# A change to a kernel

A Trainium2 kernel in raw Bass. Each change is traced through the code before it is run; then its result is given, and at the end why.

## The inputs

From the reference program:

~~~python
D_MODEL = 1024
BATCH = 1
SEQ = 512
DEPTH = 1
N_MEM = 256
MLA_HEADS = 8
QK_NOPE = 64
QK_ROPE = 32
V_HEAD = 64
Q_LORA = 384
KV_LORA = 256
MLA_WIDTH = MLA_HEADS * V_HEAD
SSM_WIDTH = 512
SSM_GROUP = 16
SSM_GROUPS = SSM_WIDTH // SSM_GROUP
SSM_STATE = 64
DT_MIN = 1e-3
DT_MAX = 1e-1
MIX_WIDTH = MLA_WIDTH + SSM_WIDTH
IN_WIDTH = Q_LORA + KV_LORA + QK_ROPE + SSM_WIDTH
X_HEADS = 4
X_HEAD_DIM = D_MODEL // X_HEADS
N_KEYS = 128
N_EXPERTS = N_KEYS * N_KEYS
PEER_HEADS = 8
PEER_TOPK = 16
D_KEY = 256
HALF_KEY = D_KEY // 2
Q_BLOCK = 128
TOK_BLOCK = 128
ROPE_THETA = 10000.0
LN_EPS = 1e-5
RMS_EPS = 1e-6
ALPHA = (2 * DEPTH) ** 0.25
BETA = (8 * DEPTH) ** -0.25
kernel_name = "hybrid_mla_s5_peer_deepnorm_layer"
~~~

The reference program's inputs, by name, type and shape:

~~~text
x: float32 [1, 512, 1024]
mem: float32 [1, 256, 1024]
positions: int32 [1, 512]
w_in: float32 [1, 1024, 1184]
g_cq: float32 [1, 384]
w_uq: float32 [1, 384, 768]
g_ckv: float32 [1, 256]
w_ukv: float32 [1, 256, 1024]
lam_re: float32 [1, 32, 64]
lam_im: float32 [1, 32, 64]
log_dt: float32 [1, 32]
b_re: float32 [1, 32, 64, 16]
b_im: float32 [1, 32, 64, 16]
c_re: float32 [1, 32, 16, 64]
c_im: float32 [1, 32, 16, 64]
d_skip: float32 [1, 32, 16]
w_glu: float32 [1, 512, 512]
b_glu: float32 [1, 512]
g_mla_out: float32 [1, 512]
g_ssm_out: float32 [1, 512]
w_out: float32 [1, 1024, 1024]
ln1_g: float32 [1, 1024]
ln1_b: float32 [1, 1024]
xq: float32 [1, 1024, 1024]
xk: float32 [1, 1024, 1024]
xv: float32 [1, 1024, 1024]
xo: float32 [1, 1024, 1024]
ln2_g: float32 [1, 1024]
ln2_b: float32 [1, 1024]
w_query: float32 [1, 1024, 2048]
sub_keys1: float32 [1, 128, 128]
sub_keys2: float32 [1, 128, 128]
u_tab: float32 [1, 16384, 1024]
v_tab: float32 [1, 16384, 1024]
ln3_g: float32 [1, 1024]
ln3_b: float32 [1, 1024]
~~~

## The kernel

This version passes the check below. Parts that the changes do not touch are left out, as marked.

~~~python
import math
from contextlib import ExitStack
import numpy as np
import concourse.bass as bass
from concourse import mybir
F32 = mybir.dt.float32
U32 = mybir.dt.uint32
I32 = mybir.dt.int32
ALU = mybir.AluOpType
ACT = mybir.ActivationFunctionType
AX = mybir.AxisListType
P = 128
D = 1024
T = 512
TC = 256
NC = T // TC
TB = TC // P
NTB = T // P
KD = D // P
M_MEM = 256
MB = M_MEM // P
H = 8
NOPE, ROPE, VH = 64, 32, 64
DQ = NOPE + ROPE
QL, KVL, SW = 384, 256, 512
XH = 4
G, NS, GC = 32, 64, 16
JT = G // 2
PH, NK, TOPK = 8, 128, 16
HK = PH * TOPK
ALPHA = 2.0 ** 0.25
MAGIC = 12582912.0
# ... lines 33 to 36 left out
PI_IN = 3.1415925
GELU_C = math.sqrt(2.0 / math.pi)
RB = 5
YBANK = 5
OB = 6
SLOTS = 4
SLOT = 2048
PW = 256
NSL = 8
DB = 4
CW = 6 * P + 32 + 16 + 1
def shape_constants():
# ... lines 49 to 60 left out
    c[0:32, 512:640] = np.tile(np.eye(32), (1, 4))
    c[0:32, 640:768] = np.tile(rot[0:32, 0:32], (1, 4))
# ... lines 63 to 67 left out
def bc(ap, axis, n):
    a = ap.unsqueeze(axis)
    shape = list(a.shape)
    shape[axis] = n
    return a.to_broadcast(shape)
# ... lines 73 to 123 left out
        for tb in range(TB):
            jobs += [(("ks", c, tb, g), "act") for g in range(4)]
    return jobs
JOBS = jobs_of_pe()
NUM = {name: n for n, (name, _) in enumerate(JOBS)}
EMPTIED = {}
# ... lines 130 to 150 left out
PIECES = weight_pieces()
PNUM = {p[0]: n for n, p in enumerate(PIECES)}
LANDED = {}
# ... lines 154 to 157 left out
def peer_items():
    out = [("u", 0, n) for n in range(HK // NSL)] + [("w", 0)]
    out += [("uv", 1, n) for n in range(2 * HK // NSL)] + [("w", 1), ("o", 0)]
    return out + [("v", 1, n) for n in range(HK // NSL)] + [("o", 1)]
# ... lines 162 to 180 left out
ITEMS = peer_items()
TICKS = chain_ticks()
LEFT_OVER = 6
def items_at_ticks():
    whole = sum(w for _, w in TICKS)
    n = len(ITEMS) - LEFT_OVER
    at, served, out = 0.0, 0, {}
    for key, w in TICKS:
        at += w
        upto = int(n * at / whole + 1e-6)
        out[key] = ITEMS[served:upto]
        served = upto
    return out, ITEMS[served:]
AT_TICK, LAST_ITEMS = items_at_ticks()
UNIT0 = {("u", 0): 0, ("uv", 1): 16, ("v", 1): 48, ("u", 2): 64, ("uv", 3): 80, ("v", 3): 112}
def build(nc, a, consts, out, stop=None):
    ctx = ExitStack()
    with ctx:
        def sb(name, cols, dt=F32, rows=P):
            return ctx.enter_context(nc.sbuf_tensor(name, [rows, cols], dt))
        def sem(name):
            return ctx.enter_context(nc.semaphore(name))
        ring = sb("weight_ring", SLOTS * SLOT)
        xcur_t = sb("xcur", NTB * D)
# ... lines 205 to 221 left out
        diag_t = sb("diag", 2 * DB * P)
        peer_t = sb("peer_small", 3 * 2 * HK + 3 * 2 * NSL)
# ... lines 224 to 228 left out
        ident = cst[:, 0:128]
# ... lines 230 to 237 left out
        xcur = xcur_t[:, :].rearrange("p (t d) -> p t d", t=NTB)
# ... lines 239 to 242 left out
        V = v_t[:, :].rearrange("p (t n) -> p t n", t=NTB)
# ... lines 244 to 246 left out
        BT = BT_t[:, :].rearrange("p (i c m) -> p i c m", i=2, c=4)
        CT = CT_t[:, :].rearrange("p (i j h) -> p i j h", i=2, j=JT)
# ... lines 249 to 265 left out
        PT = scratch[:, 3328:4352].rearrange("p (k t) -> p k t", k=NTB)
# ... lines 267 to 299 left out
        rowbuf = [rowbuf_t[:, D * s:D * (s + 1)] for s in range(NSL)]
        diag = diag_t[:, :].rearrange("p (q s m) -> p q s m", q=2, s=DB)
        hbuf = peer_t[:, 0:256].rearrange("p (q n) -> p q n", q=2)
        wbuf = peer_t[:, 256:512].rearrange("p (q n) -> p q n", q=2)
        gel = peer_t[:, 512:768].rearrange("p (q n) -> p q n", q=2)
        h8 = peer_t[:, 768:784].rearrange("p (q n) -> p q n", q=2)
        w8 = peer_t[:, 784:800].rearrange("p (q n) -> p q n", q=2)
# ... lines 307 to 316 left out
        psum = ctx.enter_context(nc.psum_tensor("banks", [P, 8, 512], F32))
        def bank_of(name):
            return psum[:, NUM[name] % RB, :]
# ... lines 320 to 332 left out
        dve_c = sem("dve_chain")
# ... lines 334 to 368 left out
        row_land = [sem("row_land%d" % i) for i in range(NSL)]
        u_done = sem("u_done")
        v_done = sem("v_done")
        stage_ok = sem("stage_ok")
        dots_ok = sem("dots_ok")
        w8_ok = sem("w8_ok")
        h_ok = sem("h_ok")
        h_act = sem("h_act")
        w_ok = sem("w_ok")
        diag_ok = sem("diag_ok")
        peer_out = sem("peer_out")
# ... lines 380 to 382 left out
        def wslot(name):
            n = PNUM[name]
            _, _, k, cols_, _ = PIECES[n]
            at = n % SLOTS * SLOT
            return ring[:, at:at + k * cols_].rearrange("p (k n) -> p k n", k=k)
        def wait_piece(eng, name):
            eng.wait_ge(w_land[PNUM[name] % SLOTS], LANDED[name])
            return wslot(name)
        def wait_emptied(eng, name):
            eng.wait_ge(emptied[JOBS[NUM[name]][1]], EMPTIED[name])
        def wait_job(eng, name):
            eng.wait_ge(pe_done, NUM[name] + 1)
        deep = {n: a[n][0].rearrange("(k p) n -> p k n", p=P) for n in ("w_in", "w_out", "w_query", "xq", "xk", "xv", "xo", "w_glu")}
        def piece_transfers(name):
# ... lines 397 to 409 left out
        def _(sp):
            def load_x(c):
                if c:
                    wait_job(sp, ("mem", 15))
                sp.dma_start(xcur[:, c * TB:(c + 1) * TB, :],
                             a["x"][0, c * TC:(c + 1) * TC, :].rearrange("(t p) d -> p t d", p=P)).then_inc(x_land, 16)
            def load_piece(n):
                name = PIECES[n][0]
                if n >= SLOTS:
                    wait_job(sp, PIECES[n - SLOTS][1])
                for dst, src in piece_transfers(name):
                    sp.dma_start(dst, src).then_inc(w_land[n % SLOTS], 16)
            sp.dma_start(cst[:, :], consts).then_inc(c_land, 16)
            sp.dma_start(rows[0:16, :], a["lam_re"][0].rearrange("(j g) q -> j (g q)", g=2)).then_inc(par_land, 16)
# ... lines 424 to 426 left out
            for name, n in (("g_ckv", 2), ("g_cq", 3), ("d_skip", 4), ("b_glu", 4), ("g_mla_out", 4), ("g_ssm_out", 4)):
                src = a[name][0].rearrange("g h -> (g h)") if name == "d_skip" else a[name][0]
                sp.dma_start(rows[at:at + n, :], src.rearrange("(c p) -> c p", p=P)).then_inc(par_land, 16)
                at += n
            load_x(0)
# ... lines 432 to 446 left out
            for tb in range(NTB):
                sp.wait_ge(fin_ok, tb + 1)
                sp.dma_start(out[0, tb * P:(tb + 1) * P, :], xcur[:, tb, :]).then_inc(out_land, 16)
            sp.wait_ge(out_land, 16 * NTB)
        def server(serve):
            left = [key for key, _ in TICKS]
            def tick(*key):
                if key in AT_TICK:
                    assert left.pop(0) == key, key
                    for item in AT_TICK[key]:
                        serve(*item)
            return tick
        @block.tensor
        def _(pe):
            order = iter(JOBS)
            def bank(name):
                assert next(order)[0] == name
                n = NUM[name]
                if n >= RB:
                    wait_emptied(pe, JOBS[n - RB][0])
                return psum[:, n % RB, :]
            def product(outp, pairs):
                for i, (l, r) in enumerate(pairs):
                    last = pe.matmul(outp, l, r, start=(i == 0), stop=(i == len(pairs) - 1))
                return last
            def add_rows(base, first, p, slots, i=0):
                for d, s in enumerate(slots):
                    pe.wait_ge(row_land[s], i * 16 + 16 * (base + 1))
                    row = rowbuf[s]
                    st = first and d == 0
                    pe.matmul(psum[:, OB, :], diag[:, p, d, :], row[:, 0:512], start=st, stop=False, skip_group_check=True)
                    pe.matmul(psum[:, OB + 1, :], diag[:, p, d, :], row[:, 512:D], start=st, stop=False,
                              skip_group_check=True).then_inc(v_done, 1)
            def serve_at(kind, tb, n, p, i=0):
                if kind not in ("uv", "v"):
                    return
                base = UNIT0[(kind, tb)] + n
                if kind == "uv":
                    if n == 0 and type(i) is int and tb > 1:
                        pe.wait_ge(peer_out, tb - 1)
                    pe.wait_ge(diag_ok, i + (HK * (tb - 1) // DB + n + 1))
                    add_rows(base, n == 0 and type(i) is int, p, (1, 3, 5, 7), i)
                elif kind == "v":
                    if n == 0 and type(i) is int:
                        pe.wait_ge(peer_out, tb)
                    for half in range(2):
                        pe.wait_ge(diag_ok, i * 2 + (HK * tb // DB + 2 * n + half + 1))
                        add_rows(base, n == 0 and type(i) is int and half == 0, half, range(4 * half, 4 * half + 4), i)
            def serve(kind, tb, n=0):
                serve_at(kind, tb, n, n % 2)
            tick = server(serve)
            def transposed(name, c, ready):
                for k in range(KD):
                    b = bank((name, c, k))
                    if k == 0:
                        ready()
                    for tb in range(TB):
                        last = pe.transpose(b[:, tb * P:(tb + 1) * P], xcur[:, c * TB + tb, k * P:(k + 1) * P], ident)
                    last.then_inc(pe_done, 1)
                    if k in (3, 7):
                        tick(name, c, k)
            def channels(name, w, j, act_in, depth):
                b = bank(name)
                product(b[:, 0:TC], [(w[:, k, j * P:(j + 1) * P], act_in(k)) for k in range(depth)]).then_inc(pe_done, 1)
            pe.wait_ge(c_land, 16)
            for c in range(NC):
                if c == 0:
                    pe.wait_ge(rows_ok, 1)
                    pe.transpose(bank(("cols",))[:, 0:69], rows[0:69, :], ident[0:69, 0:69]).then_inc(pe_done, 1)
                transposed("xT", c, lambda: pe.wait_ge(x_land, 16 * (c + 1)))
                if c == 0:
# ... lines 518 to 553 left out
                pe.matmul(b[:, 0:TC], rep, kraw[0:ROPE, :], start=True, stop=True)
                pe.matmul(b[:, TC:2 * TC], reprot, kraw[0:ROPE, :], start=True, stop=True).then_inc(pe_done, 1)
                if c == 0:
                    pe.wait_ge(bt_ok, 1)
# ... lines 558 to 593 left out
                def bu(j):
                    b = bank(("bu", c, j))
                    q, r = j // 4, j % 4
                    for i in range(2):
                        last = pe.matmul(b[:, i * TC:(i + 1) * TC], BT[32 * r:32 * r + 32, i, q, :],
                                         uT[32 * r:32 * r + 32, q, :], start=True, stop=True)
                    last.then_inc(pe_done, 1)
                def score(i):
                    h, qb = i // TB, i % TB
                    keys = (c * TB + qb + 1) * P
                    b = bank(("sc", c, i))
                    pe.matmul(b[:, 0:keys], qT[0:DQ, h, qb * P:(qb + 1) * P], kT[0:DQ, h, 0:keys],
                              start=True, stop=True).then_inc(pe_done, 1)
                def mem_kv(i):
                    b = bank(("mem", i))
                    w = wait_piece(pe, ("xk" if i < 8 else "xv", 0, i % 8 // 2))
                    if i < 8:
                        pairs = [(w[:, k, (i % 2) * P:(i % 2 + 1) * P], memT[:, k, :]) for k in range(KD)]
                    else:
                        pairs = [(memT[:, k, (i % 2) * P:(i % 2 + 1) * P], w[:, k, :]) for k in range(KD)]
                    product(b[:, 0:PW], pairs).then_inc(pe_done, 1)
# ... lines 615 to 631 left out
                def state_out(j):
                    q, r = j // 4, j % 4
                    yb = psum[:, YBANK, (q % 2) * TC:(q % 2 + 1) * TC]
                    pe.wait_ge(st_ok, c * JT + j + 1)
                    if r == 0 and 4 * c + q >= 1:
                        pe.wait_ge(y_ok, 4 * c + q)
                    product(yb[32 * r:32 * r + 32, :],
                            [(CT[:, i, j, :], sS[:, j % 2, i, :]) for i in range(2)]).then_inc(y_mm, 1)
# ... lines 640 to 691 left out
                def xscore(i):
                    h, tb = i // TB, i % TB
                    b = bank(("xs", c, i))
                    product(b[:, 0:M_MEM], [(qTx[:, 2 * h + dc, tb * P:(tb + 1) * P], kTx[:, 2 * h + dc, :]) for dc in range(2)]).then_inc(pe_done, 1)
                def xbehind(i):
                    b = bank(("xPT", c, i))
                    pe.wait_ge(xpn, c * XH * TB + i + 1)
                    for mb in range(MB):
                        last = pe.transpose(b[:, mb * P:(mb + 1) * P], Px[:, i % 2, mb * P:(mb + 1) * P], ident)
                    last.then_inc(pe_done, 1)
                    if i % TB == TB - 1:
                        h = i // TB
                        wait_emptied(pe, ("xPT", c, i))
                        for dc in range(2):
                            b = bank(("ox", c, h, dc))
                            product(b[:, 0:TC], [(vx[:, mb, (2 * h + dc) * P:(2 * h + dc + 1) * P], PTx[:, h % 2, mb, :]) for mb in range(MB)]).then_inc(pe_done, 1)
# ... lines 708 to 716 left out
                for n in range(4):
                    w = wait_piece(pe, ("xo", c, n))
                    for tb in range(TB):
                        b = bank(("xo", c, n, tb))
                        product(b[:, 0:PW], [(oTx[:, k, tb * P:(tb + 1) * P], w[:, k, :]) for k in range(KD)]).then_inc(pe_done, 1)
                    tick("xo", c, n)
                for tb in range(TB):
                    tick("ln2", c, tb)
                transposed("x2T", c, lambda: pe.wait_ge(ln_ok, 2 * TB * c + 2 * TB))
                wait_emptied(pe, ("x2T", c, KD - 1))
                for n in range(16):
                    if n % 2 == 0:
                        w = wait_piece(pe, ("wq", c, n // 2))
                    channels(("qq", c, n), w, n % 2, x_of, KD)
                    tick("qq", c, n)
                wait_emptied(pe, ("qq", c, 15))
                for tb in range(TB):
                    for g in range(4):
# ... lines 735 to 752 left out
        def _(act):
            chain = [0]
            def step(ins):
                ins.then_inc(act_c, 1)
                chain[0] += 1
                act.wait_ge(act_c, chain[0])
            order = iter([n for n, e in JOBS if e == "act"])
            def take(name, ops):
                assert next(order) == name, name
                wait_job(act, name)
                ops(bank_of(name)).then_inc(emptied["act"], 1)
            def take_exp(name, out_, scale, bias, total, signal, count):
                assert next(order) == name, name
                wait_job(act, name)
                b = bank_of(name)
                act.activation(out_, b[:, 0:out_.shape[1]], ACT.Exp, bias=bias, scale=scale, accum_out=total).then_inc(signal, 1)
                act.wait_ge(signal, count)
                act.sem_inc(emptied["act"], 1)
            def copy(dst, src):
                return act.copy(dst, src)
            devs = [0]
            def deviation():
                devs[0] += 1
                act.wait_ge(var_ok, devs[0])
                act.activation(std[:, 0:1], mv[:, 1:2], ACT.Sqrt, bias=kc[:, 1:2]).then_inc(std_ok, 1)
            loads = [0]
            def load_ln(g, b, after):
                if after:
                    act.wait_ge(ln_ok, after)
                act.dma_start(lngb[:, 0:D], a[g][0:1, :].to_broadcast([P, D])).then_inc(ln_land, 16)
                act.dma_start(lngb[:, D:2 * D], a[b][0:1, :].to_broadcast([P, D])).then_inc(ln_land, 16)
            def make_diag(batch, q, i, per, weights):
                if not isinstance(i, int) or batch >= 2:
                    act.wait_ge(v_done, i * (DB * per) + DB * (batch - 1))
                for d in range(DB):
                    last = act.mul(diag[:, q, d, :], ident, weights[:, d:d + 1])
                last.then_inc(diag_ok, 1)
            def serve(kind, tb, n=0):
                if kind == "w":
                    act.wait_ge(h_ok, tb + 1)
                    act.activation(gel[:, tb % 2, :], gel[:, tb % 2, :], ACT.Tanh, scale=GELU_C).then_inc(h_act, 1)
                elif kind == "uv":
                    if n == 0:
                        act.wait_ge(w_ok, tb)
                    make_diag(HK * (tb - 1) // DB + n, n % 2, 0, 1, wbuf[:, (tb - 1) % 2, DB * n:DB * (n + 1)])
                elif kind == "v":
                    if n == 0:
                        act.wait_ge(w_ok, tb + 1)
                    for half in range(2):
                        at = NSL * n + DB * half
                        make_diag(HK * tb // DB + 2 * n + half, half, 0, 2, wbuf[:, tb % 2, at:at + DB])
            staged = [0]
            def serve_loop(kind, tb, units):
                w0 = staged[0]
                wide, vt = (DB, tb - 1) if kind == "uv" else (NSL, tb)
                with act.Fori(1, units // 2) as m:
                    i = m * 2
                    for p in range(2):
                        act.copy(w8[:, p, 0:wide], wbuf[:, vt % 2, bass.ds(i * wide + wide * p, wide)]).then_inc(w8_ok, 1)
                        act.wait_ge(w8_ok, i + (w0 - 2 + p + 1))
                        for half in range(wide // DB):
                            q = p if kind == "uv" else half
                            make_diag(HK * vt // DB + wide // DB * p + half, q, i, wide // DB,
                                      w8[:, p, DB * half:DB * half + DB])
                staged[0] += units - 2
            tick = server(serve)
            load_ln("ln1_g", "ln1_b", 0)
# ... lines 820 to 827 left out
            step(act.activation(absr, red, ACT.Abs))
            act.activation(cosr, absr, ACT.Sin, scale=-1.0, bias=kc[:, 2:3]).then_inc(par_act, 1)
            act.wait_ge(par_dve, 4)
            f = ang[:, 0:512]
            act.activation(trig_t[:, 512:1024], f, ACT.Sin, scale=6.283185).then_inc(trig_ok, 1)
            step(act.activation(ang[:, 512:1024], f, ACT.Abs))
            act.activation(trig_t[:, 0:512], ang[:, 512:1024], ACT.Sin, scale=-6.283185, bias=kc[:, 2:3]).then_inc(trig_ok, 1)
            act.wait_ge(par_dve, 5)
            f = ang[:, 1024:1536]
            act.activation(ropeS, f, ACT.Sin).then_inc(trig_ok, 1)
            step(act.activation(ang[:, 1536:2048], f, ACT.Abs))
            act.activation(ropeC, ang[:, 1536:2048], ACT.Sin, scale=-1.0, bias=kc[:, 2:3]).then_inc(trig_ok, 1)
            for c in range(NC):
                tok = slice(c * TC, (c + 1) * TC)
                def transposed(name):
                    for k in range(KD):
                        take((name, c, k), lambda b: copy(actT[:, k, :], b[:, 0:TC]))
                        if k in (3, 7):
                            tick(name, c, k)
                if c:
                    wait_job(act, ("qq", c - 1, 15))
                transposed("xT")
                if c == 0:
# ... lines 851 to 863 left out
                    def ops(b):
                        act.activation(sq5[:, n, :], b[:, 0:TC], ACT.Square).then_inc(sq_ok, 1)
                        return copy(cT[:, n, :], b[:, 0:TC])
# ... lines 867 to 873 left out
                def ops(b):
                    act.activation(rms[:, 0:TC], b[:, 0:TC], ACT.Sqrt, scale=1.0 / KVL, bias=kc[:, 0:1])
                    return act.activation(rms[:, TC:2 * TC], b[:, TC:2 * TC], ACT.Sqrt, scale=1.0 / QL, bias=kc[:, 0:1])
# ... lines 877 to 882 left out
                    def ops(b):
                        copy(qT[0:NOPE, 2 * i, :], b[0:NOPE, 0:TC])
                        return copy(qT[0:NOPE, 2 * i + 1, :], b[NOPE:2 * NOPE, 0:TC])
# ... lines 886 to 888 left out
                    def ops(b):
                        copy(kT[0:NOPE, 2 * i, tok], b[0:NOPE, 0:TC])
                        return copy(kT[0:NOPE, 2 * i + 1, tok], b[NOPE:2 * NOPE, 0:TC])
# ... lines 892 to 896 left out
                def exps(i):
                    keys = (c * TB + i % TB + 1) * P
                    act.wait_ge(smax, c * JT + i + 1)
                    if i == 0:
                        act.wait_ge(q_ok, 2 * (c + 1))
                    if i >= 2:
                        wait_job(act, ("PT", c, i - 2))
                    take_exp(("sc", c, i), Pq[:, i % 2, 0:keys], DQ ** -0.5, nmax[:, i % 2:i % 2 + 1],
                             rsum[:, i % 2:i % 2 + 1], pexp, c * JT + i + 1)
# ... lines 906 to 930 left out
                act.wait_ge(gl_dve, 4 * c + 2)
                act.activation(g1, g1, ACT.Tanh, scale=GELU_C).then_inc(gl_act, 1)
                wait_emptied(act, ("pv", c, H - 1))
                wait_job(act, ("pv", c, H - 1))
# ... lines 935 to 943 left out
                act.wait_ge(gl_dve, 4 * c + 4)
                act.activation(g1, g2, ACT.Square, scale=0.5).then_inc(sqm, 1)
                for n in range(4):
                    last = act.mul(yT[:, n, :], g2[:, n * TC:(n + 1) * TC], kcol[:, 4 + n:5 + n])
# ... lines 948 to 960 left out
                def xexps(i):
                    act.wait_ge(xsmax, c * XH * TB + i + 1)
                    if i >= 2:
                        wait_job(act, ("xPT", c, i - 2))
                    take_exp(("xs", c, i), Px[:, i % 2, :], 1.0 / 16, nmax[:, 2 + i % 2:3 + i % 2],
                             rsum[:, 2 + i % 2:3 + i % 2], xexp, c * XH * TB + i + 1)
# ... lines 967 to 1014 left out
        def _(pool):
            chain = [0]
            def step(ins):
                ins.then_inc(pool_c, 1)
                chain[0] += 1
                pool.wait_ge(pool_c, chain[0])
            def gather(s, table, index):
                pool.indirect_dma_start(rowbuf[s], None, a[table][0], bass.IndirectOffsetOnAxis(index, 0)).then_inc(row_land[s], 16)
            def wait_buffer(kind, tb, n, s, i, dyn):
                d, v = pool.wait_ge, None
                if kind == "u":
                    if n == 0 and not dyn:
                        if tb:
                            pool.wait_ge(v_done, HK * tb - NSL + s + 1)
                    else:
                        pool.wait_ge(u_done, i * NSL + (HK * tb + NSL * (n - 1) + s + 1))
                elif kind == "uv":
                    if n == 0 and not dyn:
                        pool.wait_ge(u_done, HK * tb - NSL + s + 1)
                    elif s % 2 == 0:
                        pool.wait_ge(u_done, i * 4 + (HK * tb + 4 * (n - 1) + s // 2 + 1))
                    else:
                        pool.wait_ge(v_done, i * 4 + (HK * (tb - 1) + 4 * (n - 1) + s // 2 + 1))
                else:
                    if n == 0 and not dyn:
                        if s % 2 == 0:
                            pool.wait_ge(u_done, HK * (tb + 1) - 4 + s // 2 + 1)
                        else:
                            pool.wait_ge(v_done, HK * tb - 4 + s // 2 + 1)
                    else:
                        pool.wait_ge(v_done, i * NSL + (HK * tb + NSL * (n - 1) + s + 1))
            def serve(kind, tb, n=0):
                if kind in ("w", "o"):
                    return
                if n == 0 and kind != "v":
                    pool.wait_ge(route_ok, tb + 1)
                for s in range(NSL):
                    wait_buffer(kind, tb, n, s, 0, False)
                    if kind == "uv":
                        t_, hk = (tb, 4 * n + s // 2) if s % 2 == 0 else (tb - 1, 4 * n + s // 2)
                    else:
                        t_, hk = tb, NSL * n + s
                    table = "v_tab" if kind == "v" or (kind == "uv" and s % 2) else "u_tab"
                    gather(s, table, ids_t[:, t_ * HK + hk:t_ * HK + hk + 1])
            tick = server(serve)
            stages = [0]
            def serve_loop(kind, tb, units):
                base = stages[0]
                with pool.Fori(1, units // 2) as m:
                    i = m * 2
                    for p in range(2):
                        if kind == "uv":
                            st = idstage[:, p, :].rearrange("p (n e) -> p n e", e=2)
                            pool.tensor_copy(st[:, :, 0], ids_t[:, bass.ds(i * 4 + (tb * HK + 4 * p), 4)])
                            pool.tensor_copy(st[:, :, 1], ids_t[:, bass.ds(i * 4 + ((tb - 1) * HK + 4 * p), 4)]).then_inc(stage_ok, 1)
                        else:
                            pool.tensor_copy(idstage[:, p, :], ids_t[:, bass.ds(i * NSL + (tb * HK + NSL * p), NSL)]).then_inc(stage_ok, 1)
                        pool.wait_ge(stage_ok, i + (base - 2 + p + 1))
                        for s in range(NSL):
                            wait_buffer(kind, tb, p, s, i, True)
                            pool.nop(nofuse=True)
                            gather(s, "v_tab" if kind == "v" or (kind == "uv" and s % 2) else "u_tab", idstage[:, p, s:s + 1])
                stages[0] += units - 2
# ... lines 1078 to 1083 left out
            def scale_x(c, name):
                for k in (3, 7):
                    if k == 7:
                        wait_job(pool, (name, c, KD - 1))
                        for tb in range(TB):
                            pool.tensor_scalar(xcur[:, c * TB + tb, :], xcur[:, c * TB + tb, :], ALPHA, 0.0, ALU.mult, ALU.add).then_inc(xscaled, 1)
                    tick(name, c, k)
            for c in range(NC):
# ... lines 1092 to 1143 left out
        def _(dve):
            chain = [0]
            def mark(ins):
                ins.then_inc(dve_c, 1)
                chain[0] += 1
            def settle():
                dve.wait_ge(dve_c, chain[0])
            def step(ins):
                mark(ins)
                settle()
            order = iter([n for n, e in JOBS if e == "dve"])
            def open_job(name):
                assert next(order) == name, name
                wait_job(dve, name)
                return bank_of(name)
# ... lines 1159 to 1169 left out
                dve.wait_ge(ln_land, ln_value)
                step(dve.tensor_tensor(z, z, lngb[:, 0:D], ALU.mult))
                dve.tensor_tensor(z, z, lngb[:, D:2 * D], ALU.add).then_inc(signal, 1)
            def dot(s, tb, base, i, dst):
                dve.wait_ge(row_land[s], i * 16 + 16 * (base + 1))
                dve.tensor_tensor_reduce(out=rowbuf[s], in0=rowbuf[s], in1=xcur[:, tb, :], scale=1.0, scalar=0.0,
                                         op0=ALU.mult, op1=ALU.add, accum_out=dst).then_inc(u_done, 1)
            def serve(kind, tb, n=0):
                if kind == "w":
                    dve.wait_ge(u_done, HK * (tb + 1))
                    h_, g_, w_ = hbuf[:, tb % 2, :], gel[:, tb % 2, :], wbuf[:, tb % 2, :]
                    step(dve.tensor_tensor(g_, h_, h_, ALU.mult))
                    step(dve.tensor_scalar(g_, g_, 0.044715, 1.0, ALU.mult, ALU.add))
                    dve.tensor_tensor(g_, g_, h_, ALU.mult).then_inc(h_ok, 1)
                    step(dve.tensor_scalar(h_, h_, 0.5, None, ALU.mult))
                    dve.wait_ge(h_act, tb + 1)
                    step(dve.scalar_tensor_tensor(out=g_, in0=g_, scalar=1.0, in1=h_, op0=ALU.add, op1=ALU.mult))
                    dve.tensor_tensor(w_, g_, gates_t[:, tb * HK:(tb + 1) * HK], ALU.mult).then_inc(w_ok, 1)
                    return
                if kind == "o":
                    dve.wait_ge(v_done, HK * (tb + 1))
                    z2 = xcur[:, tb, :].rearrange("p (i n) -> p i n", i=2)
                    dve.scalar_tensor_tensor(out=z2, in0=z2, scalar=ALPHA, in1=psum[:, OB:OB + 2, :],
                                             op0=ALU.mult, op1=ALU.add).then_inc(peer_out, 1)
                    return
                base = UNIT0[(kind, tb)] + n
                if kind == "u":
                    for s in range(NSL):
                        hk = NSL * n + s
                        dot(s, tb, base, 0, hbuf[:, tb % 2, hk:hk + 1])
                elif kind == "uv":
                    for s in range(0, NSL, 2):
                        hk = 4 * n + s // 2
                        dot(s, tb, base, 0, hbuf[:, tb % 2, hk:hk + 1])
            tick = server(serve)
            stored = [0]
            def serve_loop(kind, tb, units):
                if kind == "v":
                    return
                s0, base = stored[0], UNIT0[(kind, tb)]
                n_dots = NSL if kind == "u" else 4
                with dve.Fori(1, units // 2) as m:
                    i = m * 2
                    for p in range(2):
                        for d in range(n_dots):
                            dot(d if kind == "u" else 2 * d, tb, base + p, i, h8[:, p, d:d + 1])
                        dve.wait_ge(u_done, i * n_dots + (HK * tb + n_dots * (p + 1)))
                        dve.tensor_copy(hbuf[:, tb % 2, bass.ds(i * n_dots + n_dots * p, n_dots)], h8[:, p, 0:n_dots]).then_inc(dots_ok, 1)
                        dve.wait_ge(dots_ok, i + (s0 - 2 + p + 1))
                stored[0] += units - 2
            li, dtl, dt, mag, cosr, sinr, absr, a1, red = par[1:10]
            lr = par[0]
            k_, th, t0, t1, nr, ni, den, fre, fim, rden, rt, rhi, rlo = par[10:23]
# ... lines 1223 to 1233 left out
            dve.tensor_tensor(a1, lr, dt, ALU.mult).then_inc(par_dve, 1)
            def reduce_angle(dst, src, kbuf):
                step(dve.tensor_scalar(kbuf, src, INV2PI, MAGIC, ALU.mult, ALU.add))
                step(dve.tensor_scalar(kbuf, kbuf, -MAGIC, None, ALU.add))
                step(dve.scalar_tensor_tensor(out=dst, in0=kbuf, scalar=-C1, in1=src, op0=ALU.mult, op1=ALU.add))
                step(dve.scalar_tensor_tensor(out=dst, in0=kbuf, scalar=-C2, in1=dst, op0=ALU.mult, op1=ALU.add))
                step(dve.scalar_tensor_tensor(out=dst, in0=kbuf, scalar=-C3, in1=dst, op0=ALU.mult, op1=ALU.add))
                return dve.tensor_scalar(dst, dst, PI_IN, -PI_IN, ALU.min, ALU.max)
# ... lines 1242 to 1338 left out
                def row_max(i):
                    keys = (c * TB + i % TB + 1) * P
                    wait_job(dve, ("sc", c, i))
                    if c or i:
                        dve.wait_ge(smax, c * JT + i)
                    b = bank_of(("sc", c, i))
                    step(dve.tensor_tensor(b[:, keys - P:keys], b[:, keys - P:keys], causal, ALU.add))
                    step(dve.tensor_reduce(gsum[:, 0:1], b[:, 0:keys], AX.X, ALU.max, negate=True))
                    dve.tensor_scalar(nmax[:, i % 2:i % 2 + 1], gsum[:, 0:1], DQ ** -0.5, None, ALU.mult).then_inc(smax, 1)
                def take_y(q):
                    dve.wait_ge(y_mm, c * JT + 4 * q + 4)
                    dve.scalar_tensor_tensor(out=yT[:, q, :], in0=uT[:, q, :], scalar=cols[:, 53 + q:54 + q],
                                             in1=psum[:, YBANK, (q % 2) * TC:(q % 2 + 1) * TC], op0=ALU.mult, op1=ALU.add).then_inc(y_ok, 1)
# ... lines 1352 to 1417 left out
                def xrow_max(i):
                    wait_job(dve, ("xs", c, i))
                    if c or i:
                        dve.wait_ge(xsmax, c * XH * TB + i)
                    b = bank_of(("xs", c, i))
                    step(dve.tensor_reduce(gsum[:, 2:3], b[:, 0:M_MEM], AX.X, ALU.max, negate=True))
                    dve.tensor_scalar(nmax[:, 2 + i % 2:3 + i % 2], gsum[:, 2:3], 1.0 / 16, None, ALU.mult).then_inc(xsmax, 1)
# ... lines 1425 to 1450 left out
                    def top16(vals, idx, n, s0, s1):
                        lo, hi = slice(16 * n, 16 * n + 8), slice(16 * n + 8, 16 * n + 16)
                        step(dve.max(vals[:, lo], s0))
                        mark(dve.max_index(idx[:, lo], vals[:, lo], s0))
                        step(dve.match_replace(s1, vals[:, lo], s0, -3e38))
                        step(dve.max(vals[:, hi], s1))
                        mark(dve.max_index(idx[:, hi], vals[:, hi], s1))
# ... lines 1458 to 1518 left out
NAMES = ["x", "mem", "positions", "w_in", "g_cq", "w_uq", "g_ckv", "w_ukv", "lam_re", "lam_im", "log_dt", "b_re", "b_im",
         "c_re", "c_im", "d_skip", "w_glu", "b_glu", "g_mla_out", "g_ssm_out", "w_out", "ln1_g", "ln1_b", "xq", "xk", "xv",
         "xo", "ln2_g", "ln2_b", "w_query", "sub_keys1", "sub_keys2", "u_tab", "v_tab", "ln3_g", "ln3_b"]
STOP = None
def kernel(**inputs):
# ... lines 1524 to 1527 left out
    for name in NAMES:
        arr = np.ascontiguousarray(inputs[name])
        arrays["in_" + name] = arr
        args[name] = nc.dram_tensor("in_" + name, arr.shape, mybir.dt.from_np(arr.dtype), kind="ExternalInput").ap()
    arrays["in_consts"] = shape_constants()
    consts = nc.dram_tensor("in_consts", (P, CW), F32, kind="ExternalInput").ap()
    out = nc.dram_tensor("out", (1, T, D), F32, kind="ExternalOutput").ap()
# ... lines 1535 to 1538 left out
~~~

## The check

Each version is built for the chip and then run in the instruction-level simulator with its race detector on. The run must end, and the outputs must be finite and agree with the reference within bounds. A version can fail by a data race, a semaphore race, a deadlock, NaN or inf, wrong values, a read of memory that it has not written, or a refusal by the build. The simulator fills memory that was never written with NaN and refuses most reads of bytes that still belong to an earlier tile.

## Change 1, to the kernel above

~~~diff
--- before.py
+++ after.py
@@ -192,7 +192,39 @@
         served = upto
     return out, ITEMS[served:]
 AT_TICK, LAST_ITEMS = items_at_ticks()
-UNIT0 = {("u", 0): 0, ("uv", 1): 16, ("v", 1): 48, ("u", 2): 64, ("uv", 3): 80, ("v", 3): 112}
+STAGE = {item: key[0] for key, items in AT_TICK.items() for item in items}
+RUNS = [("u", 0, 16), ("uv", 1, 32), ("v", 1, 16), ("u", 2, 16), ("uv", 3, 32), ("v", 3, 16)]
+UNITS = [(kind, tb, n) for kind, tb, units in RUNS for n in range(units)]
+UNIT_NO = {unit: i for i, unit in enumerate(UNITS)}
+V_SLOTS = {"u": (), "uv": (1, 3, 5, 7), "v": tuple(range(NSL))}
+FEW = {"proj": 1, "lat": 1, "glu": 1, "mix": 2, "ln1": 1, "x1T": 2, "qx": 2, "xu": 1, "xo": 1, "ln2": 1, "x2T": 2, "qq": 2}
+def vector_slots(kind, tb, n):
+    if kind == "v":
+        return (3, 7)
+    return V_SLOTS[kind][4 - FEW.get(STAGE.get((kind, tb, n)), 0):] if kind == "uv" else ()
+def rows_used():
+    count = {"u": 0, "v": 0, "x": 0}
+    used, after = {}, []
+    for unit in UNITS:
+        used[unit] = {}
+        v = 0
+        for s in range(NSL):
+            eng = "u" if s not in V_SLOTS[unit[0]] else "x" if s in vector_slots(*unit) else "v"
+            count[eng] += 1
+            used[unit][s] = (eng, count[eng])
+            v += s in V_SLOTS[unit[0]]
+            if eng != "u" and v % DB == 0:
+                after.append(count["v"])
+    return used, after
+USED, AFTER_BATCH = rows_used()
+def in_loop(unit, s, back):
+    kind, tb, n = unit
+    eng, at = USED[(kind, tb, 1)][s]
+    per = sum(e == eng for e, _ in USED[(kind, tb, 1)].values())
+    return eng, per, at + (n - 1 - back) * per
+def rows_of_block(tb, eng):
+    last = ("uv", tb + 1, 31) if tb % 2 == 0 else ("v", tb, 15)
+    return max((n for i in range(UNIT_NO[last] + 1) for e, n in USED[UNITS[i]].values() if e == eng), default=0)
 def build(nc, a, consts, out, stop=None):
     ctx = ExitStack()
     with ctx:
@@ -369,6 +401,8 @@
         row_land = [sem("row_land%d" % i) for i in range(NSL)]
         u_done = sem("u_done")
         v_done = sem("v_done")
+        x_done = sem("x_done")
+        used_sem = {"u": u_done, "v": v_done, "x": x_done}
         stage_ok = sem("stage_ok")
         dots_ok = sem("dots_ok")
         w8_ok = sem("w8_ok")
@@ -469,29 +503,27 @@
                 for i, (l, r) in enumerate(pairs):
                     last = pe.matmul(outp, l, r, start=(i == 0), stop=(i == len(pairs) - 1))
                 return last
-            def add_rows(base, first, p, slots, i=0):
-                for d, s in enumerate(slots):
-                    pe.wait_ge(row_land[s], i * 16 + 16 * (base + 1))
-                    row = rowbuf[s]
-                    st = first and d == 0
-                    pe.matmul(psum[:, OB, :], diag[:, p, d, :], row[:, 0:512], start=st, stop=False, skip_group_check=True)
-                    pe.matmul(psum[:, OB + 1, :], diag[:, p, d, :], row[:, 512:D], start=st, stop=False,
-                              skip_group_check=True).then_inc(v_done, 1)
             def serve_at(kind, tb, n, p, i=0):
                 if kind not in ("uv", "v"):
                     return
-                base = UNIT0[(kind, tb)] + n
-                if kind == "uv":
-                    if n == 0 and type(i) is int and tb > 1:
-                        pe.wait_ge(peer_out, tb - 1)
-                    pe.wait_ge(diag_ok, i + (HK * (tb - 1) // DB + n + 1))
-                    add_rows(base, n == 0 and type(i) is int, p, (1, 3, 5, 7), i)
-                elif kind == "v":
-                    if n == 0 and type(i) is int:
-                        pe.wait_ge(peer_out, tb)
-                    for half in range(2):
-                        pe.wait_ge(diag_ok, i * 2 + (HK * tb // DB + 2 * n + half + 1))
-                        add_rows(base, n == 0 and type(i) is int and half == 0, half, range(4 * half, 4 * half + 4), i)
+                first = n == 0 and type(i) is int
+                vt = tb - 1 if kind == "uv" else tb
+                unit = (kind, tb, n)
+                if first and vt:
+                    pe.wait_ge(peer_out, vt)
+                for m, s in enumerate(V_SLOTS[kind]):
+                    half = p if kind == "uv" else m // DB
+                    per = len(V_SLOTS[kind]) // DB
+                    if m % DB == 0:
+                        pe.wait_ge(diag_ok, i * per + (HK * vt // DB + per * n + m // DB + 1))
+                    if s in vector_slots(*unit):
+                        continue
+                    pe.wait_ge(row_land[s], i * 16 + 16 * (UNIT_NO[unit] + 1))
+                    row, d = rowbuf[s], diag[:, half, m % DB, :]
+                    st = first and m == 0
+                    pe.matmul(psum[:, OB, :], d, row[:, 0:512], start=st, stop=False, skip_group_check=True)
+                    pe.matmul(psum[:, OB + 1, :], d, row[:, 512:D], start=st, stop=False,
+                              skip_group_check=True).then_inc(v_done, 1)
             def serve(kind, tb, n=0):
                 serve_at(kind, tb, n, n % 2)
             tick = server(serve)
@@ -781,11 +813,19 @@
                     act.wait_ge(ln_ok, after)
                 act.dma_start(lngb[:, 0:D], a[g][0:1, :].to_broadcast([P, D])).then_inc(ln_land, 16)
                 act.dma_start(lngb[:, D:2 * D], a[b][0:1, :].to_broadcast([P, D])).then_inc(ln_land, 16)
-            def make_diag(batch, q, i, per, weights):
-                if not isinstance(i, int) or batch >= 2:
-                    act.wait_ge(v_done, i * (DB * per) + DB * (batch - 1))
+            def make_diag(unit, half, q, weights, i=0):
+                kind, tb, n = unit
+                vt = tb - 1 if kind == "uv" else tb
+                batches = len(V_SLOTS[kind]) // DB
+                batch = HK * vt // DB + batches * n + half
+                if type(i) is not int:
+                    per = AFTER_BATCH[batch + batches] - AFTER_BATCH[batch]
+                    act.wait_ge(v_done, i * per + (AFTER_BATCH[batch] - 2 // batches * per))
+                elif batch >= 2:
+                    act.wait_ge(v_done, AFTER_BATCH[batch - 2])
                 for d in range(DB):
-                    last = act.mul(diag[:, q, d, :], ident, weights[:, d:d + 1])
+                    if V_SLOTS[kind][DB * half + d] not in vector_slots(*unit):
+                        last = act.mul(diag[:, q, d, :], ident, weights[:, d:d + 1])
                 last.then_inc(diag_ok, 1)
             def serve(kind, tb, n=0):
                 if kind == "w":
@@ -794,13 +834,13 @@
                 elif kind == "uv":
                     if n == 0:
                         act.wait_ge(w_ok, tb)
-                    make_diag(HK * (tb - 1) // DB + n, n % 2, 0, 1, wbuf[:, (tb - 1) % 2, DB * n:DB * (n + 1)])
+                    make_diag((kind, tb, n), 0, n % 2, wbuf[:, (tb - 1) % 2, DB * n:DB * (n + 1)])
                 elif kind == "v":
                     if n == 0:
                         act.wait_ge(w_ok, tb + 1)
                     for half in range(2):
                         at = NSL * n + DB * half
-                        make_diag(HK * tb // DB + 2 * n + half, half, 0, 2, wbuf[:, tb % 2, at:at + DB])
+                        make_diag((kind, tb, n), half, half, wbuf[:, tb % 2, at:at + DB])
             staged = [0]
             def serve_loop(kind, tb, units):
                 w0 = staged[0]
@@ -808,12 +848,14 @@
                 with act.Fori(1, units // 2) as m:
                     i = m * 2
                     for p in range(2):
+                        for x in vector_slots(kind, tb, 1)[-1:]:
+                            _, per, at = in_loop((kind, tb, p), x, 2)
+                            act.wait_ge(x_done, i * per + at)
                         act.copy(w8[:, p, 0:wide], wbuf[:, vt % 2, bass.ds(i * wide + wide * p, wide)]).then_inc(w8_ok, 1)
                         act.wait_ge(w8_ok, i + (w0 - 2 + p + 1))
                         for half in range(wide // DB):
                             q = p if kind == "uv" else half
-                            make_diag(HK * vt // DB + wide // DB * p + half, q, i, wide // DB,
-                                      w8[:, p, DB * half:DB * half + DB])
+                            make_diag((kind, tb, p), half, q, w8[:, p, DB * half:DB * half + DB], i)
                 staged[0] += units - 2
             tick = server(serve)
             load_ln("ln1_g", "ln1_b", 0)
@@ -1020,36 +1062,20 @@
                 pool.wait_ge(pool_c, chain[0])
             def gather(s, table, index):
                 pool.indirect_dma_start(rowbuf[s], None, a[table][0], bass.IndirectOffsetOnAxis(index, 0)).then_inc(row_land[s], 16)
-            def wait_buffer(kind, tb, n, s, i, dyn):
-                d, v = pool.wait_ge, None
-                if kind == "u":
-                    if n == 0 and not dyn:
-                        if tb:
-                            pool.wait_ge(v_done, HK * tb - NSL + s + 1)
-                    else:
-                        pool.wait_ge(u_done, i * NSL + (HK * tb + NSL * (n - 1) + s + 1))
-                elif kind == "uv":
-                    if n == 0 and not dyn:
-                        pool.wait_ge(u_done, HK * tb - NSL + s + 1)
-                    elif s % 2 == 0:
-                        pool.wait_ge(u_done, i * 4 + (HK * tb + 4 * (n - 1) + s // 2 + 1))
-                    else:
-                        pool.wait_ge(v_done, i * 4 + (HK * (tb - 1) + 4 * (n - 1) + s // 2 + 1))
-                else:
-                    if n == 0 and not dyn:
-                        if s % 2 == 0:
-                            pool.wait_ge(u_done, HK * (tb + 1) - 4 + s // 2 + 1)
-                        else:
-                            pool.wait_ge(v_done, HK * tb - 4 + s // 2 + 1)
-                    else:
-                        pool.wait_ge(v_done, i * NSL + (HK * tb + NSL * (n - 1) + s + 1))
+            def wait_buffer(unit, s, i=0):
+                if type(i) is not int:
+                    eng, per, at = in_loop(unit, s, 1)
+                    pool.wait_ge(used_sem[eng], i * per + at)
+                elif UNIT_NO[unit]:
+                    eng, at = USED[UNITS[UNIT_NO[unit] - 1]][s]
+                    pool.wait_ge(used_sem[eng], at)
             def serve(kind, tb, n=0):
                 if kind in ("w", "o"):
                     return
                 if n == 0 and kind != "v":
                     pool.wait_ge(route_ok, tb + 1)
                 for s in range(NSL):
-                    wait_buffer(kind, tb, n, s, 0, False)
+                    wait_buffer((kind, tb, n), s)
                     if kind == "uv":
                         t_, hk = (tb, 4 * n + s // 2) if s % 2 == 0 else (tb - 1, 4 * n + s // 2)
                     else:
@@ -1071,7 +1097,7 @@
                             pool.tensor_copy(idstage[:, p, :], ids_t[:, bass.ds(i * NSL + (tb * HK + NSL * p), NSL)]).then_inc(stage_ok, 1)
                         pool.wait_ge(stage_ok, i + (base - 2 + p + 1))
                         for s in range(NSL):
-                            wait_buffer(kind, tb, p, s, i, True)
+                            wait_buffer((kind, tb, p), s, i)
                             pool.nop(nofuse=True)
                             gather(s, "v_tab" if kind == "v" or (kind == "uv" and s % 2) else "u_tab", idstage[:, p, s:s + 1])
                 stages[0] += units - 2
@@ -1170,13 +1196,25 @@
                 dve.wait_ge(ln_land, ln_value)
                 step(dve.tensor_tensor(z, z, lngb[:, 0:D], ALU.mult))
                 dve.tensor_tensor(z, z, lngb[:, D:2 * D], ALU.add).then_inc(signal, 1)
-            def dot(s, tb, base, i, dst):
-                dve.wait_ge(row_land[s], i * 16 + 16 * (base + 1))
-                dve.tensor_tensor_reduce(out=rowbuf[s], in0=rowbuf[s], in1=xcur[:, tb, :], scale=1.0, scalar=0.0,
+            def dot(unit, s, dst, i=0):
+                dve.wait_ge(row_land[s], i * 16 + 16 * (UNIT_NO[unit] + 1))
+                dve.tensor_tensor_reduce(out=rowbuf[s], in0=rowbuf[s], in1=xcur[:, unit[1], :], scale=1.0, scalar=0.0,
                                          op0=ALU.mult, op1=ALU.add, accum_out=dst).then_inc(u_done, 1)
+            def add_row(unit, s, weight, i=0):
+                kind, tb, n = unit
+                z = xcur[:, tb - 1 if kind == "uv" else tb, :]
+                dve.wait_ge(row_land[s], i * 16 + 16 * (UNIT_NO[unit] + 1))
+                if type(i) is not int:
+                    _, per, at = in_loop(unit, s, 0)
+                    dve.wait_ge(x_done, i * per + (at - 1))
+                elif USED[unit][s][1] > 1:
+                    dve.wait_ge(x_done, USED[unit][s][1] - 1)
+                dve.scalar_tensor_tensor(out=z, in0=rowbuf[s], scalar=weight, in1=z, op0=ALU.mult, op1=ALU.add).then_inc(x_done, 1)
             def serve(kind, tb, n=0):
                 if kind == "w":
                     dve.wait_ge(u_done, HK * (tb + 1))
+                    z = xcur[:, tb, :]
+                    mark(dve.tensor_scalar(z, z, ALPHA, None, ALU.mult))
                     h_, g_, w_ = hbuf[:, tb % 2, :], gel[:, tb % 2, :], wbuf[:, tb % 2, :]
                     step(dve.tensor_tensor(g_, h_, h_, ALU.mult))
                     step(dve.tensor_scalar(g_, g_, 0.044715, 1.0, ALU.mult, ALU.add))
@@ -1185,38 +1223,48 @@
                     dve.wait_ge(h_act, tb + 1)
                     step(dve.scalar_tensor_tensor(out=g_, in0=g_, scalar=1.0, in1=h_, op0=ALU.add, op1=ALU.mult))
                     dve.tensor_tensor(w_, g_, gates_t[:, tb * HK:(tb + 1) * HK], ALU.mult).then_inc(w_ok, 1)
+                    dve.wait_ge(w_ok, tb + 1)
                     return
                 if kind == "o":
-                    dve.wait_ge(v_done, HK * (tb + 1))
+                    dve.wait_ge(v_done, rows_of_block(tb, "v"))
+                    if rows_of_block(tb, "x"):
+                        dve.wait_ge(x_done, rows_of_block(tb, "x"))
                     z2 = xcur[:, tb, :].rearrange("p (i n) -> p i n", i=2)
-                    dve.scalar_tensor_tensor(out=z2, in0=z2, scalar=ALPHA, in1=psum[:, OB:OB + 2, :],
-                                             op0=ALU.mult, op1=ALU.add).then_inc(peer_out, 1)
+                    dve.tensor_tensor(z2, z2, psum[:, OB:OB + 2, :], ALU.add).then_inc(peer_out, 1)
                     return
-                base = UNIT0[(kind, tb)] + n
-                if kind == "u":
-                    for s in range(NSL):
-                        hk = NSL * n + s
-                        dot(s, tb, base, 0, hbuf[:, tb % 2, hk:hk + 1])
-                elif kind == "uv":
-                    for s in range(0, NSL, 2):
-                        hk = 4 * n + s // 2
-                        dot(s, tb, base, 0, hbuf[:, tb % 2, hk:hk + 1])
+                for s in range(NSL):
+                    if s in vector_slots(kind, tb, n):
+                        vt, hk = (tb - 1, 4 * n + s // 2) if kind == "uv" else (tb, NSL * n + s)
+                        add_row((kind, tb, n), s, wbuf[:, vt % 2, hk:hk + 1])
+                    elif s not in V_SLOTS[kind]:
+                        hk = NSL * n + s if kind == "u" else 4 * n + s // 2
+                        dot((kind, tb, n), s, hbuf[:, tb % 2, hk:hk + 1])
             tick = server(serve)
-            stored = [0]
+            stored, staged = [0], [0]
             def serve_loop(kind, tb, units):
-                if kind == "v":
-                    return
-                s0, base = stored[0], UNIT0[(kind, tb)]
-                n_dots = NSL if kind == "u" else 4
+                s0, w0 = stored[0], staged[0]
+                n_dots = NSL - len(V_SLOTS[kind])
                 with dve.Fori(1, units // 2) as m:
                     i = m * 2
                     for p in range(2):
-                        for d in range(n_dots):
-                            dot(d if kind == "u" else 2 * d, tb, base + p, i, h8[:, p, d:d + 1])
-                        dve.wait_ge(u_done, i * n_dots + (HK * tb + n_dots * (p + 1)))
-                        dve.tensor_copy(hbuf[:, tb % 2, bass.ds(i * n_dots + n_dots * p, n_dots)], h8[:, p, 0:n_dots]).then_inc(dots_ok, 1)
-                        dve.wait_ge(dots_ok, i + (s0 - 2 + p + 1))
-                stored[0] += units - 2
+                        unit = (kind, tb, p)
+                        if vector_slots(*unit):
+                            dve.wait_ge(w8_ok, i + (w0 - 2 + p + 1))
+                        for s in range(NSL):
+                            if s in vector_slots(*unit):
+                                at = V_SLOTS[kind].index(s)
+                                add_row(unit, s, w8[:, p, at:at + 1], i)
+                            elif s not in V_SLOTS[kind]:
+                                d = s if kind == "u" else s // 2
+                                dot(unit, s, h8[:, p, d:d + 1], i)
+                        if n_dots:
+                            dve.wait_ge(u_done, i * n_dots + (HK * tb + n_dots * (p + 1)))
+                            dve.tensor_copy(hbuf[:, tb % 2, bass.ds(i * n_dots + n_dots * p, n_dots)], h8[:, p, 0:n_dots]).then_inc(dots_ok, 1)
+                            dve.wait_ge(dots_ok, i + (s0 - 2 + p + 1))
+                if kind != "v":
+                    stored[0] += units - 2
+                if kind != "u":
+                    staged[0] += units - 2
             li, dtl, dt, mag, cosr, sinr, absr, a1, red = par[1:10]
             lr = par[0]
             k_, th, t0, t1, nr, ni, den, fre, fim, rden, rt, rhi, rlo = par[10:23]
~~~

### Trace

1. The hunks, in the diff's order.
- Module tables: `UNIT0` goes. `STAGE`, `UNITS`, `UNIT_NO`, `V_SLOTS`, `vector_slots`, `USED`, `AFTER_BATCH`, `in_loop` and `rows_of_block` come in.
- Semaphores: `x_done` and the map `used_sem`.
- PE: `serve_at` skips the vector slots. It touches banks OB and OB+1, `diag`, `rowbuf`, `v_done`.
- ACT: `make_diag` takes a unit and skips some diagonals. `serve_loop` waits on `x_done` before it writes `w8`.
- Pool: `wait_buffer` is driven by the `USED` table.
- DVE: `dot` is re-signed and `add_row` is new. Item "w" scales `xcur` by ALPHA, item "o" becomes a plain add, and `serve_loop` now runs for "v".

2. Unit numbers. `RUNS` has 16, 32, 16, 16, 32 and 16 units, so the first units are 0, 16, 48, 64, 80 and 112. These equal the old `UNIT0`, so `16 * (UNIT_NO[unit] + 1)` is the old `row_land` threshold. Every slot still gets one gather of 16 per unit.

3. Which rows move? For "v" the vector slots are (3, 7). For ("uv", 1, n) they are the last 0, 1 or 2 of (1, 3, 5, 7), by stage. Items of ("uv", 3) are not in `AT_TICK`, so `FEW.get(None, 0)` gives 0 and `[4:]` is empty. Runs with a dynamic loop (u 2, uv 3, v 3) are therefore uniform from unit to unit. The stage names come from `chain_ticks`, which is left out. All engines read the same table, so an unknown name only gives fewer vector slots, consistently.

4. Could the first PSUM row be skipped, losing `start=True`? `st = first and m == 0` belongs to slot 1 for uv and slot 0 for v. At most slots 5 and 7 move for uv, and 3 and 7 for v. The start matmul on both banks is always issued. The wait `peer_out >= vt` gives 0 (none), 1, 2, 3 for the four blocks, as the removed lines did.

5. `diag_ok`. ACT increments once per batch: `last` is d=2 in a "v" half, and d=1, 2 or 3 in a uv batch, so it is always defined. PE waits `i*per + HK*vt//DB + per*n + m//DB + 1`. For v 3, N=2, half 1 that is 4+96+0+1+1 = 102. The batch has index 96+4+1 = 101, so it is the 102nd. The wait is at m = 0 and 4, before any skip. Skipped diagonals are read by nobody.

6. Reuse of `diag`. `AFTER_BATCH` is appended when v is 4 or 8. Slot 7 (uv) and slots 3 and 7 (v) are never "u", so there is one entry per batch whether the slot is "x" or "v". Block vt owns entries 32·vt onward, and `batch - 2` is the last use of the same q. In the loop, v has `batches` = 2 and per = 6, and the offset subtracts 1·6. At i=2, p=0, half 0 the wait is 12 + AFTER[96] - 6 = AFTER[96] + 6 = AFTER[98], and the batch being built is 100. For uv 3, per = 4: AFTER[64] - 8 + 8 = AFTER[64] for batch 66. Both are exact.

7. Reuse of `rowbuf`. Static: the gather waits for `USED` of the previous unit in that slot, on that engine's semaphore. At u 2, n=0 that is ("v", 1, 15), so slot 3 waits on `x_done` and slot 0 on `v_done`. Dynamic: `in_loop(unit, s, 1)` gives at(1) + (p-2)·per, plus i·per. For N=2 that is at(1), unit 1. For N=15 of v 3 (i=14, p=1), slot 7, it is at(1) - 2 + 28 = at(1) + 26, and unit 14 lies 13 units of 2 later. The counts agree. For u 2, slot s, N=2, at(1) is 256+8+s+1, the old formula's number.
Does `idstage` stay covered? Before unit N rewrites half p, unit N-1 has waited on every slot's use in N-2, and each use waited for its landing, so those gathers have read their indices.

8. `u_done` for "w" and the dots. Block u has 8·16 = 128 dots and uv has 4·32 = 128. `HK * (tb + 1)` and `HK * tb + n_dots * (p + 1)` stay right, because adds increment `x_done`.

9. Is ALPHA applied once, and after the last dot? "w" waits `u_done >= HK*(tb+1)`, so every dot on `xcur[:, tb, :]` has finished before `mark(dve.tensor_scalar(z, z, ALPHA, ...))`. The next `step` settles on the whole chain, so z has landed before any add. In uv the dots read `xcur[tb]` and the adds write `xcur[tb-1]`, which are different blocks. "o" drops ALPHA and adds PSUM. The result is ALPHA·x + vector rows + PSUM rows.

10. Same-engine read after write. The Trainium skill's page "VectorE: DVE Perf Modes" says the DRAIN does not make this safe, so each read needs a wait. `wbuf` as scalar: `dve.wait_ge(w_ok, tb + 1)` now closes "w". Consecutive adds to z: static waits for `USED - 1`, dynamic for i·2 + at(1) + (p-1)·2 - 1, which is the number before this row. For N=2, slot 3 that is at(1)+1, the count of slot 7 in unit 1. "o" waits on both `rows_of_block` values. For tb=0 these run to ("uv", 1, 31), for tb=1 to ("v", 1, 15). For tb=2 the x value is an old one already met. All hold.

11. `w8`. ACT writes half p at unit N, and DVE may still read it for N-2. ACT waits `in_loop((kind, tb, p), 7, 2)`: at N=2 that is 4 + at(1) - 6 = at(1) - 2, slot 7 of unit 0; at N=4 it is unit 2. Slot 7 is DVE's last read in a unit. The other way, DVE waits `w8_ok >= i + w0 - 2 + p + 1`. Its `staged` grows by 30 over uv 3 and not for "u". ACT has the same w0 = 30 at v 3 if its loop runs only for uv and v, which its `vt` choice implies; the call lines are left out. For v the column is `V_SLOTS[kind].index(s)` = s, and ACT copies 8 wide.

12. Overwriting `wbuf` at w 2. Readers of `wbuf[0]` for block 0 are ACT diagonals and DVE adds. "o" 0 waited for all PE rows (which waited on `diag_ok`) and for `x_done`, ahead of w 2 on DVE.

13. Is there a cycle? DVE unit N of "v" waits for slot 3 of N. Pool gathers slots 0 to 2 first, which needs PE at N-1 on slots 0 to 2, ACT's batches of N-1, and DVE's own N-1. Nothing in N-1 waits for N. PE's first v unit waits `peer_out`, and "o" stands before it in item order. In the passing code DVE's uv dot in slot 2 already depended on PE's slot 1 of the previous unit within a tick. For "v" within ticks this is a new DVE dependence, at the later stages. PE at a tick waits only for jobs issued before it. DVE's job and tick order there is partly left out, and no printed line has PE needing DVE beyond its own tick. The v 3 loop: ACT N waits for `x_done` of N-2 and v rows of N-1, both earlier units. No cycle appears.

14. Legality. The "o" `tensor_tensor` has one PSUM input and fp32 operands. `add_row` is all SBUF at partition 0 with a [P, 1] scalar, and one semaphore is added. Two register-valued waits in a row already stand on ACT before its `mul`. SBUF does not grow.

15. Weighing. No fault is found. The riskiest new access is the in-place `xcur` add with weights from `w8`. It is closed by `x_done` at-1, the `w8_ok` wait, and ACT's `in_loop(..., 2)` wait. What remains is the tick order inside the left-out parts. The forecast is a pass.

Verdict before the run: it passes the check (chance of passing: 83 in 100).

### Result

The version passed the check.

## Why change 1 passed

A near version failed with a data race:

~~~text
RaceCondition: Single-core race (core 0)
READ(peer_small) without proper synchronization with prior op WRITE(peer_small) which is DVE instruction #2529, but this READ is only synchronized with DVE instructions through #2528.
Prior Instruction I-11216 : DVE TensorTensor wait:S[dve_chain]>=1134 out=[dt.float32@peer_small_set+384:[[816, 128], [1, 128]]] in=[dt.float32@peer_small_set+640:[[816, 128], [1, 128]], dt.float32@gates_set+384:[[512, 128], [1, 128]]] op=AluOpType.mult  update:S[w_ok]++1
[cut]
~~~

From that version to this one:

~~~diff
--- before.py
+++ after.py
@@ -1224,4 +1224,5 @@
                     step(dve.scalar_tensor_tensor(out=g_, in0=g_, scalar=1.0, in1=h_, op0=ALU.add, op1=ALU.mult))
                     dve.tensor_tensor(w_, g_, gates_t[:, tb * HK:(tb + 1) * HK], ALU.mult).then_inc(w_ok, 1)
+                    dve.wait_ge(w_ok, tb + 1)
                     return
                 if kind == "o":
~~~

The change makes DVE a second reader of `wbuf`. `add_row` takes `wbuf[:, vt % 2, hk:hk + 1]` as its scalar, and item "w" writes that buffer on the same engine. Before the change only ACT read it, after `act.wait_ge(w_ok, ...)`. The line that keeps the new read right is `dve.wait_ge(w_ok, tb + 1)` after the last op of "w".

The near version lacks only that line. Its message names the write: `TensorTensor ... ALU.mult` into `peer_small_set+384`, which is `wbuf` half 1 (256 + 128), from `gates_set+384`, which is 3·128, so block 3, with `update:S[w_ok]++1`. The reader is "only synchronized with DVE instructions through #2528", one short of the write #2529. The reader is cut off; likely it is the first `add_row` of ("v", 3, 0), slot 3. Its waits are on `row_land` and `x_done`, and item "o" before it waits on `v_done` and `x_done`; none of these counts the `w_ok` write.

The rule comes from the message: issue order on DVE does not order a read behind a write. The Trainium skill's "VectorE: DVE Perf Modes" states the hazard too, but says that one intervening DVE op also removes it. A stale value on the chip is not run and not shown here.

The trace in hindsight. Step 10 decided it: "`wbuf` as scalar: `dve.wait_ge(w_ok, tb + 1)` now closes "w"". That is the one line the near version lacks. Step 15 ranked another access first, the `xcur` add with weights from `w8`. Its recounted waits hold: at N=2, slot 3, the `x_done` wait is 4 + at(1) - 2 - 1 = at(1) + 1, and ACT's is 4 + at(1) - 6 = at(1) - 2. The `AFTER_BATCH` waits also recount, to AFTER[98] for batch 100 and AFTER[64] for batch 66. Step 13 rested in part on left-out tick order, and step 11 on left-out loop calls; the pass settles both for the simulator.

To carry over. When a change gives an engine a new read of a buffer that the same engine writes, such as a per-partition scalar, look for a wait that counts that write or a later compute instruction of that engine, or an explicit drain, since waits on row landings or on other counters of that engine that were reached before that write, as here, do not cover it.
